# A change to a kernel

A Trainium2 kernel in Tile for eight cores. Each change is traced through the code before it is run; then its result is given, and at the end why.

## The inputs

From the reference program:

~~~python
D_MODEL = 1024
BATCH = 1
SEQ = 512
DEPTH = 1
ATTN_HEADS = 8
HEAD_DIM = 64
ATTN_WIDTH = ATTN_HEADS * HEAD_DIM
CONV_WIDTH = D_MODEL - ATTN_WIDTH
CONV_KERNEL = 31
D_FF = 2816
FFN_KERNEL = 3
BLOCK_Q = 128
IN_WIDTH = 3 * ATTN_WIDTH + 2 * CONV_WIDTH
EPS = 1e-6
MIX_WIDTH = D_MODEL
HG_HEADS = 4
HG_DK = 128
HG_DV = 128
HG_KEY_WIDTH = HG_HEADS * HG_DK
HG_VAL_WIDTH = HG_HEADS * HG_DV
HG_CHUNK = 64
ATT_HEADS = 8
ATT_KV_HEADS = 2
ATT_GROUP = ATT_HEADS // ATT_KV_HEADS
ATT_HD = 64
ATT_Q_WIDTH = ATT_HEADS * ATT_HD
ATT_KV_WIDTH = ATT_KV_HEADS * ATT_HD
WINDOW = 128
ATT_BLOCK = 128
HG_COLS = 2 * HG_KEY_WIDTH + 2 * HG_VAL_WIDTH
ATT_COLS = ATT_Q_WIDTH + 2 * ATT_KV_WIDTH
IN_COLS = HG_COLS + ATT_COLS
CONV_W = 3
_drawn_inputs = setup_float32
def setup_float32(seed=0):
    out = dict(first_inputs(seed))
    for name, value in second_inputs(seed + 1).items():
        if name != "x":
            out[name + "_2"] = value
    return out
def setup_float32(seed=0):
    import zlib
    import numpy as np
    out = dict(_drawn_inputs(seed))
    spreads = {}
    factors = {'norm1_g': 3.983,
     'q_norm_g': 8.0,
     'k_norm_g': 8.0,
     'conv_dw_b': 4.268,
     'conv_ln_g': 5.813,
     'conv_ln_b': 8.0,
     'norm2_g': 4.181,
     'ffn_dw_b': 8.0,
     'norm_mix_w_2': 3.323,
     'b_attn_2': 47.008,
     'hg_norm_w_2': 18.988,
     'sinks_2': 64.0,
     'norm_ffn_w_2': 12.406,
     'conv_b_2': 17.893,
     'final_norm_w_2': 22.957}
    for name, (base, spread) in spreads.items():
        noise = np.random.default_rng([zlib.crc32(name.encode()), seed]).standard_normal(out[name].shape)
        drawn = base * np.exp(spread * noise) if base else spread * noise
        out[name] = __import__('jax').numpy.asarray(drawn.astype(out[name].dtype))
    for name, factor in factors.items():
        out[name] = (out[name] * factor).astype(out[name].dtype)
    return out
def setup_inputs():
    return {k: jnp.asarray(v).astype(jnp.bfloat16) for k, v in setup_float32(0).items()}
~~~

## The kernel

This version passes the check below. Parts that the changes do not touch are left out, as marked.

~~~python
from contextlib import ExitStack
import concourse.bass as bass
from concourse import mybir
BF = mybir.dt.bfloat16
F32 = mybir.dt.float32
HF = mybir.dt.float16
ALU = mybir.AluOpType
ACTF = mybir.ActivationFunctionType
AX = mybir.AxisListType
ENG = mybir.EngineType
GROUPS = [list(range(8))]
EPS = 1e-6
NEG = -1.0e9
ALL8 = ("core_a", "core_b", "hbm")
TW = (128, 128, 96)
LO = slice(0, 64)
HI = slice(64, 128)
# ... lines 18 to 38 left out
def _body(tc, ins, outs):
# ... lines 40 to 42 left out
    vec = nc.vector
    pool = nc.gpsimd
    mm = nc.tensor.matmul
# ... lines 46 to 50 left out
    def all_gather(*pairs):
        exchange(*pairs, repeat="R p f -> S p R f")
    def all_to_all(dst, src):
        exchange((dst, src), rearrange="R p S f -> S p R f")
    def after(dma, ins):
        tc.add_manual_dep(dma.ins, ins.ins.name,
                          mybir.DependencyInfo(mybir.DependencyClass.Sync, mybir.DependencyReason.DATA), reason="weights behind the exchange")
# ... lines 58 to 64 left out
    ):
        def bank(name):
            return pm.tile([128, 512], F32, name=name, tag="mm")
        def small(name):
            return pq.tile([128, 512], F32, name=name, tag="sm")
        def tbank(name, dt):
            return ptp.tile([128, 1024], dt, name=name, tag="tp")
        ph1 = ExitStack()
        w1 = ph1.enter_context(tc.sbuf_pool(name="w1", bufs=1))
        x_sb = w1.tile([128, 4, 1024], BF, name="x_sb")
        xv = ins["x"][0].rearrange("(t p) d -> p t d", p=128)
        for t in range(4):
            nc.sync.dma_start(out=x_sb[:, t, :], in_=xv[:, t, :])
        pid = nc.sync.partition_id()
        rg = pid // 2
        cg = pid % 2
        kv = pid // 4
        nc.scalar.preload_act_table_set("natural_log_exp_and_others")
        vta = cst.tile([128, 128], BF, name="vta")
        vec.memset(vta[:], 0.0)
        vtb = cst.tile([128, 128], BF, name="vtb")
        vec.memset(vtb[:], 0.0)
# ... lines 87 to 90 left out
        qd(out=vta[0:8, :], in_=rows(ins["norm1_g"][0]))
        qd(out=vta[8:9, 0:64], in_=ins["q_norm_g"][:, :])
        qd(out=vta[8:9, 64:128], in_=ins["k_norm_g"][:, :])
        qd(out=vta[10:26, 0:64], in_=ins["conv_dw_w"][0, 0:31:2, :])
        qd(out=vta[10:25, 64:128], in_=ins["conv_dw_w"][0, 1:31:2, :])
        win = wts.tile([128, 8, 320], BF, name="win")
        for i, off in enumerate((1536, 2048, 0, 512, 1024)):
            nc.sync.dma_start(
                out=win[:, :, i * 64:(i + 1) * 64],
# ... lines 100 to 112 stand in the diff
            sp(out=rowc(r), in_=twice(ins[nm][:, :]))
        xo = wk.tile([128, 512], BF, name="xo")
        sp(out=xo[:], in_=ins["x"][0][bass.ds(rg * 128, 128), half])
# ... lines 116 to 128 stand in the diff
            sp(out=vtb[base + 9:base + 11, :], in_=ins[bn][0, 0:256].rearrange("(j p) -> j p", p=128))
            sp(out=vtb[base + 11:base + 12, 0:96], in_=ins[bn][:, 256:352])
        sp(out=vtb[72:74, :], in_=ins["lb_logits_2"][:, :])
        sp(out=vtb[74:75, 64:128], in_=ins["hg_norm_w_2"][:, :])
        sp(out=vtb[75:76, 0:64], in_=ins["b_attn_2"][:, bass.ds(pid * 64, 64)])
        sp(out=vtb[75:76, 64:128], in_=ins["b_attn_2"][:, bass.ds(kv * 64 + 512, 64)])
        bv = cst.tile([1, 64], BF, name="bv")
# ... lines 136 to 141 stand in the diff
                           fill=1.0, base=0, channel_multiplier=1)
        mhalf = cst.tile([128, 4], F32, name="mhalf")
        pool.memset(mhalf[:], -0.5)
        wz = cst.tile([128, 512], BF, name="wz")
        vec.memset(wz[:], 0.0)
        onesf = cst.tile([128, 128], F32, name="onesf")
        vec.memset(onesf[:], 1.0)
        ones = cst.tile([128, 128], BF, name="ones")
        vec.memset(ones[:], 1.0)
        bd = cst.tile([128, 128], BF, name="bd")
        vec.memset(bd[:], 0.0)
        vec.memset(bd[LO, 0:64], 1.0)
        vec.memset(bd[HI, 64:128], 1.0)
        hind = cst.tile([128, 2], F32, name="hind")
        vec.memset(hind[:], 0.0)
        vec.memset(hind[LO, 0:1], 1.0)
        vec.memset(hind[HI, 1:2], 1.0)
        eps_t = cst.tile([128, 1], F32, name="eps_t")
        vec.memset(eps_t[:], EPS)
        ident = cst.tile([128, 128], BF, name="ident")
        vec.tensor_copy(ident[:], identf[:])
        identh = cst.tile([128, 128], HF, name="identh")
        vec.tensor_copy(identh[:], identf[:])
        idst = cst.tile([128, 64], F32, name="idst")
        vec.tensor_copy(idst[LO, :], identf[LO, 0:64])
        vec.tensor_copy(idst[HI, :], identf[HI, 64:128])
        zer = cst.tile([128, 512], F32, name="zer")
        vec.memset(zer[:], 0.0)
        cpad = w1.tile([128, 544], HF, name="cpad")
        vec.memset(cpad[:], 0.0)
        msk1 = cst.tile([128, 128], BF, name="msk1")
# ... lines 173 to 175 left out
        msk2 = cst.tile([128, 256], BF, name="msk2")
        pool.memset(msk2[:], 0.0)
        pool.affine_select(out=msk2[:, 0:128], in_=msk2[:, 0:128], pattern=[[1, 128]], compare_op=ALU.is_gt,
                           fill=NEG, base=0, channel_multiplier=-1)
        pool.affine_select(out=msk2[:, 128:256], in_=msk2[:, 128:256], pattern=[[-1, 128]], compare_op=ALU.is_ge,
                           fill=NEG, base=0, channel_multiplier=1)
        tri = cst.tile([128, 128], F32, name="tri")
        pool.memset(tri[:], 1.0)
        pool.affine_select(out=tri[:], in_=tri[:], pattern=[[1, 128]], compare_op=ALU.is_ge,
# ... lines 185 to 197 stand in the diff
        act(junk2[:], x_sb[:, 0, :], ACTF.Square, accum_out=ssq[:, 0:1])
        act(junk2[:], x_sb[:, 1, :], ACTF.Square, accum_out=ssq[:, 1:2])
        act(junk2[:], x_sb[:, 3, :], ACTF.Square, accum_out=ssq[:, 3:4])
        vec.scalar_tensor_tensor(junk[:], x_sb[:, 2, :], 1.0, x_sb[:, 2, :], ALU.mult, ALU.mult, accum_out=ssq[:, 2:3])
        vec.tensor_copy(va[:], tpa[:, 0:128])
        def rsqrt(o, i, scale):
            act(o, i, ACTF.Ln, scale=scale, bias=eps_t[:])
            act(o, o, ACTF.Exp, scale=-0.5)
        def spread(cols, name, src=None):
            n = cols.shape[1]
            dg = wk.tile([128, n, 128], F32, name=name + "_dg", tag="dg", bufs=2)
            vec.tensor_tensor(dg[:], identf[:].unsqueeze(1).broadcast_to([128, n, 128]),
                              cols.unsqueeze(2).broadcast_to([128, n, 128]), ALU.mult)
            return dg[:].rearrange("p t r -> p (t r)")
        xg = w1.tile([128, 8, 512], HF, name="xg")
        ab_ps = bank("ab_ps")
        rstd1 = w1.tile([128, 4], F32, name="rstd1")
# ... lines 215 to 236 stand in the diff
                           va[:, 10:26].unsqueeze(2).broadcast_to([128, 16, 64]), ALU.mult)
        def row_rstd(ss, name):
            r = wk.tile([128, 4], F32, name=name)
            pool.tensor_scalar(r[:], ss, 1.0 / 1024, EPS, ALU.mult, ALU.add)
            pool.tensor_tensor(r[:], r[:], mhalf[:], ALU.pow)
            return r
        qk_ps = bank("qk_ps")
        for k in range(8):
            mm(qk_ps[:], lhsT=win[:, k, 128:256], rhs=xg[:, k, :], start=(k == 0), stop=(k == 7))
        ab = w1.tile([128, 512], F32, name="ab")
        vec.tensor_tensor(ab[:], ab_ps[:], rb1[:], ALU.mult)
        def sigmoid_exp(o, i):
            act(o, i, ACTF.Exp, scale=-1.0)
            act(o, o, ACTF.Ln, bias=1.0)
            act(o, o, ACTF.Exp, scale=-1.0)
        sgb = w1.tile([64, 512], F32, name="sgb")
        sigmoid_exp(sgb[:], ab[HI, :])
        qk = w1.tile([128, 512], F32, name="qk")
        vec.tensor_tensor(qk[:], qk_ps[:], rb1[:], ALU.mult)
        vec.tensor_tensor(cpad[LO, 30:542], ab[LO, :], sgb[:], ALU.mult)
        vec.tensor_copy(cpad[HI, 29:541], cpad[LO, 30:542])
        v_ps = bank("v_ps")
        for t in range(4):
            for k in range(8):
                mm(v_ps[:, t * 64:(t + 1) * 64], lhsT=xg[:, k, t * 128:(t + 1) * 128],
                   rhs=win[:, k, 256:320], start=(k == 0), stop=(k == 7))
        qks = w1.tile([128, 512], BF, name="qks")
        act(qks[:], qk[:], ACTF.Square)
        qss = small("qss")
        mm(qss[:], lhsT=bd[:], rhs=qks[:], start=True, stop=True)
# ... lines 267 to 278 left out
        vc = cst.tile([128, 3], F32, name="vc")
# ... lines 280 to 287 left out
        cvo = w1.tile([128, 256], F32, name="cvo")
        act(cvo[:], cv_ps[:, 0:256], ACTF.Identity, bias=vc[:, 0:1])
        csq = w1.tile([128, 256], F32, name="csq")
        pool.tensor_tensor(csq[:], cvo[:], cvo[:], ALU.mult)
        zs = {}
        def z_block(i):
            w = 128 * (i + 1)
            z = bank("z")
            mm(z[:, 0:w], lhsT=qT[:, i * 128:(i + 1) * 128], rhs=kT[:, 0:w], start=True, stop=False)
            mm(z[:, w - 128:w], lhsT=ident[:], rhs=msk1[:], start=False, stop=True)
            zs[i] = z
        aws = {}
        def sb_scan(i):
            w = 128 * (i + 1)
            sg = w1.tile([128, 512], F32, name="sg", tag="sg", bufs=2)
            act(sg[:, 0:w], zs[i][:, 0:w], ACTF.Sigmoid, scale=-0.125)
            pr = w1.tile([128, 513], F32, name="pr", tag="pr", bufs=3)
            pool.memset(pr[:, w:w + 1], 1.0)
            vec.tensor_tensor_scan(pr[:, 0:w][:, ::-1], sg[:, 0:w][:, ::-1], zer[:, 0:w], 1.0, ALU.mult, ALU.add)
            prs[i] = pr
        def sb_diff(i, eng):
            w = 128 * (i + 1)
            aws[i] = aw = w1.tile([128, 512], HF, name="aw", tag="aw", bufs=3)
            eng.tensor_tensor(aw[:, 0:w], prs[i][:, 1:w + 1], prs[i][:, 0:w], ALU.subtract)
        prs = {}
        at_ps = bank("at_ps")
        def av_block(i):
            w = 128 * (i + 1)
            tp = tbank("tpw", HF)
            for j in range(i + 1):
# ... lines 318 to 323 stand in the diff
        z_block(3)
        st_ps = small("st_ps")
        for c in range(2):
            mm(st_ps[:, c:4:2], lhsT=cvo[:, c * 128:(c + 1) * 128], rhs=hind[:], start=True, stop=True)
            mm(st_ps[:, 4 + c:8:2], lhsT=csq[:, c * 128:(c + 1) * 128], rhs=hind[:], start=True, stop=True)
        st = w1.tile([128, 8], F32, name="st")
        vec.tensor_copy(st[:], st_ps[:, 0:8])
        st_all = w1.tile([128, 8, 8], F32, name="st_all")
        all_gather((st_all[:], st[:]))
        sb_scan(3)
        sb_diff(3, pool)
        z_block(2)
        sb_scan(2)
# ... lines 337 to 351 stand in the diff
        vec.tensor_tensor(msq[:], ms[:, 4:8], msq[:], ALU.subtract)
        vec.tensor_scalar(msq[:], msq[:], 0.0, EPS, ALU.max, ALU.add)
        lrs = w1.tile([128, 4], F32, name="lrs")
# ... lines 355 to 362 stand in the diff
            for h in range(2):
# ... lines 364 to 384 stand in the diff
        act(p1[LO, :, 0, :], a4, ACTF.Copy)
        for h in range(2):
# ... lines 387 to 394 stand in the diff
        all_to_all(mx[:], pay1[:])
        def scaled(xt, gcol, name):
            t = wk.tile([128, 4, 128], F32, name=name, tag="xresg", bufs=2)
# ... lines 398 to 403 stand in the diff
        def residual(bk, res, resg, gcol, name, dt, final=False):
            xn = wk.tile([128, 4, 128], F32, name=name, tag="xres", bufs=3)
            sq = wk.tile([128, 4, 128], BF, name=name + "_sq", tag="n_sq")
            ss = small(name + "_ss")
            pays, evs = [], []
            for h in range(2):
                pays.append(wk.tile([128, 128 + h], F32, name=name + "_p%d" % h, tag="n_p%d" % h))
                evs.append(wk.tile([128, 8, 128 + h], F32, name=name + "_e%d" % h, tag="n_e%d" % h, bufs=2))
            p16 = [t[:].bitcast(dt) for t in pays]
            def pay(h):
                for k in range(2):
                    vec.scalar_tensor_tensor(p16[h][:, k * 128:(k + 1) * 128], bk[h][:, k * 128:(k + 1) * 128],
                                             vb[:, gcol + 2 * h + k:gcol + 2 * h + k + 1], resg[:, 2 * h + k, :], ALU.mult, ALU.add)
            def plain(h):
                vec.tensor_tensor(xn[:, 2 * h:2 * h + 2, :], bk[h][:, 0:256].rearrange("p (k t) -> p k t", k=2), res[:, 2 * h:2 * h + 2, :], ALU.add)
# ... lines 419 to 424 stand in the diff
            pay(1)
            vec.tensor_copy(pays[1][:, 128:129], ss[:, 0:1])
            all_gather((evs[0][:], pays[0][:]), (evs[1][:], pays[1][:]))
            return xn, [t[:].bitcast(dt) for t in evs], evs[1][:, :, 128]
        def row_sums(sv, name):
            s4 = wk.tile([128, 4], F32, name=name + "_s4")
            vec.tensor_tensor(s4[:], sv[:, 0:8:2], sv[:, 1:8:2], ALU.add)
            return row_rstd(s4[:], name + "_rs")
        def hblk(evs, n):
            h, c, k = n // 4, (n // 2) % 2, n % 2
            return c * 4 + h * 2 + k, evs[h][:, c:8:2, k * 128:(k + 1) * 128]
        marks_op = {}
        def out_proj(w, m, name):
            bk = []
            for h in range(2):
                ps = bank(name + "_ps")
                for d in range(2):
                    for r in range(8):
                        c = (2 * h + d) * 128
                        i = mm(ps[:, d * 128:(d + 1) * 128], lhsT=w[:, r, c:c + 128], rhs=m[:, r, :], start=(r == 0), stop=(r == 7))
                        marks_op.setdefault(name, i)
                bk.append(ps)
# ... lines 447 to 460 stand in the diff
            def gate_a(j, ps):
                w = TW[j]
                gs[j] = g = wk.tile([128, 514], F32, name=name + "_g", tag="ffn_g", bufs=3)
                pool.memset(g[:, 0:2], 0.0)
                vec.tensor_tensor(g[0:w, 2:514], ps, rb[0:w, :], ALU.mult)
                as_[j] = a0 = wk.tile([128, 512], F32, name=name + "_a0", tag="ffn_a", bufs=3)
                act(a0[0:w], g[0:w, 2:514], ACTF.Identity, scale=tapc(j, 2), bias=vb[0:w, vbase + 9 + j:vbase + 10 + j])
            def gate_b(j):
                w = TW[j]
                g, a0 = gs[j], as_[j]
                vec.scalar_tensor_tensor(a0[0:w], g[0:w, 1:513], tapc(j, 1), a0[0:w], ALU.mult, ALU.add)
                vec.scalar_tensor_tensor(a0[0:w], g[0:w, 0:512], tapc(j, 0), a0[0:w], ALU.mult, ALU.add)
                s = wk.tile([128, 512], F32, name=name + "_s", tag="ffn_s", bufs=2)
                act(s[0:w], a0[0:w], ACTF.Silu)
                s2 = wk.tile([128, 512], F32, name=name + "_s2", tag="ffn_s2", bufs=3)
                pool.tensor_tensor(s2[0:w], s[0:w], rb[0:w, :], ALU.mult)
                s2s[j] = s2
            def val(j, ps):
                w = TW[j]
                pay = wk.tile([128, 8, 128], dt, name=name + "_pay%d" % j, tag="f_pay%d" % j)
                pv = pay[0:w].rearrange("p (r s) t -> p r s t", s=2)
                r4 = lambda a: a.rearrange("p (r t) -> p r t", r=4)
                vec.tensor_tensor(pv[:, :, 0, :], r4(ps), r4(s2s[j][0:w]), ALU.mult)
                vec.tensor_copy(pv[:, :, 1, :], pv[:, :, 0, :])
                rc = wk.tile([128, 8, 128], dt, name=name + "_rc%d" % j, tag="f_rc%d" % j)
# ... lines 486 to 500 stand in the diff
            gate_a(2, g2)
            gate_b(1)
            gate_b(2)
            val(0, u0)
            u1 = up(480, 128, "_u1")
            val(1, u1)
            u2 = up(608, 96, "_u2")
            val(2, u2)
            bk = [bank(name + "_d%d" % h) for h in range(2)]
            def down(j, h, first, last):
                w = TW[j]
                for r in range(8):
                    for d in range(2):
                        c = (2 * h + d) * 128
                        mm(bk[h][:, d * 128:(d + 1) * 128], lhsT=wd[0:w, r, j, c:c + 128], rhs=rcs[j][0:w, r, :],
                           start=(first and r == 0 and d == 0), stop=(last and r == 7 and d == 1), skip_group_check=True)
            for j in range(3):
                for h in range(2):
                    down(j, h, j == 0, j == 2)
            return bk, marks
        bk1 = out_proj(wout, mx, "x1")
        x1, e1, sums1 = residual(bk1, xoT, xog, 0, "x1", HF)
# ... lines 523 to 528 stand in the diff
                           (448, rg * 128 - cg * 64 + 1088, 64), (512, pid * 64 + 1024, 64),
                           (576, kv * 64 + 2688, 64), (0, rg * 128, 128), (384, pid * 64 + 1536, 64)):
            after(sp(out=win2[:, :, lo:lo + n], in_=w2[:, bass.ds(off, n)].rearrange("(k p) c -> p k c", p=128)), mk1["up"])
        x2, e2, sums2 = residual(bkf, x1, x1g, 4, "x2", HF)
        _dump("x2", x2[:])
        ph2 = ExitStack()
        w2p = ph2.enter_context(tc.sbuf_pool(name="w2p", bufs=1, reuse_waits="tile"))
        def f32t(name, shape=(128, 512)):
            return w2p.tile(list(shape), F32, name=name)
        nc.scalar.preload_act_table_set("natural_log_exp_and_others")
        lbd = f32t("lbd", (128, 1))
        pool.tensor_tensor(lbd[:], vb[:, 72:73], vb[:, 73:74], ALU.subtract)
# ... lines 541 to 543 left out
        pool.tensor_scalar(oml[:], lb[:], -1.0, 1.0, ALU.mult, ALU.add)
        nml = f32t("nml", (128, 1))
        pool.tensor_scalar(nml[:], oml[:], -1.0, None, ALU.mult)
        sink = f32t("sink", (128, 1))
        pool.tensor_copy(sink[:], sink_b[:])
        qb8 = f32t("qb8", (128, 1))
        pool.tensor_scalar(qb8[:], vb[:, 75:76], 0.125, None, ALU.mult)
        vbl = w2p.tile([128, 4, 2, 128], HF, name="vbl")
        pool.memset(vbl[:], 0.0)
        ge = f32t("ge", (128, 8))
        pool.memset(ge[:], 0.0)
        bvp = small("bvp")
# ... lines 556 to 561 stand in the diff
                b, h = hblk(e2, s)
                marks[lo] = mm(ps.rearrange("p (r t) -> p r t", r=4), lhsT=win2[:, b, lo:lo + n], rhs=h, start=(s == 0), stop=(s == 7))
        hf_ps = bank("hf_ps")
        qk2_ps = bank("qk2_ps")
        proj2(128, 128, hf_ps[:], range(4))
        proj2(256, 128, qk2_ps[:], range(4))
        proj2(128, 128, hf_ps[:], range(4, 8))
        s42 = f32t("s42", (128, 4))
        vec.tensor_tensor(s42[:], sums2[:, 0:8:2], sums2[:, 1:8:2], ALU.add)
        rs2 = f32t("rs2", (128, 4))
        rsqrt(rs2[:], s42[:], 1.0 / 1024)
        rbd2 = spread(rs2[:], "m")
        rb2ps = small("rb2ps")
        mm(rb2ps[:], lhsT=onesf[:], rhs=rbd2, start=True, stop=True)
        proj2(256, 128, qk2_ps[:], range(4, 8))
        rb2 = f32t("rb2")
        act(rb2[:], rb2ps[:], ACTF.Copy)
        hfs = f32t("hfs")
        vec.tensor_tensor(hfs[:], hf_ps[:], rb2[:], ALU.mult)
# ... lines 581 to 583 left out
        vec.tensor_tensor(qks2[:], qk2_ps[:], rb2[:], ALU.mult)
        lnf = f32t("lnf")
        act(lnf[:], sf[:], ACTF.Ln, scale=oml[:], bias=lb[:])
        kk = f32t("kk")
        pool.tensor_scalar(kk[:], sf[:], nml[:], oml[:], ALU.mult, ALU.add)
        q2 = w2p.tile([64, 512], HF, name="q2")
        vec.tensor_scalar(q2[:], qks2[LO, :], 0.125, qb8[LO, :], ALU.mult, ALU.add)
        k2 = w2p.tile([64, 512], HF, name="k2")
        vec.tensor_scalar(k2[:], qks2[HI, :], vb[HI, 75:76], None, ALU.add)
        vn = w2p.tile([128, 4, 192], HF, name="vn")
# ... lines 594 to 599 stand in the diff
                   rhs=win2[:, c * 4 + h * 2 + k, 448:640], start=(s == 0), stop=(s == 7))
        for t in range(4):
            act(vn[:, t, :], vcol(t), ACTF.Copy, scale=rs2[:, t:t + 1])
        pool.tensor_tensor(vn[:, :, 128:192], vn[:, :, 128:192], bvb[:].unsqueeze(1).broadcast_to([128, 4, 64]), ALU.add)
# ... lines 604 to 621 stand in the diff
        bcf = bc[:].rearrange("p i l -> p (i l)")
        en = f32t("en")
        act(en[:], bcf, ACTF.Exp, scale=-1.0)
        ep = f32t("ep")
        act(ep[:], bcf, ACTF.Exp)
        gd = f32t("gd", (128, 7))
        pool.tensor_tensor(gd[:], cb[:, 1:8, 31], cb[:, 0:7, 31], ALU.subtract)
        act(ge[:, 0:7], gd[:], ACTF.Exp)
        ger = f32t("ger", (128, 64, 8))
# ... lines 631 to 643 stand in the diff
        for t in range(4):
# ... lines 645 to 654 stand in the diff
        for h in range(2):
            hv = hu[h][:].rearrange("p (v i) -> p i v", i=8)
            for t in range(4):
                mm(hv[:, 2 * t:2 * t + 2, :], lhsT=kn[:, t, :], rhs=vbl[:, t, :, h * 64:(h + 1) * 64], start=True, stop=True)
# ... lines 659 to 679 stand in the diff
            for i in (2 * t, 2 * t + 1):
                if i:
                    mm(o_ps[:, i * 64:(i + 1) * 64], lhsT=T[:, :, i - 1], rhs=qt[:, i * 64:(i + 1) * 64], start=False, stop=(i == 2 * t + 1))
        osq = w2p.tile([128, 512], BF, name="osq")
        act(osq[:], o_ps[:], ACTF.Square)
        pb = w2p.tile([128, 4, 256], HF, name="pb")
# ... lines 686 to 697 stand in the diff
        pT = w2p.tile([128, 1024], HF, name="pT")
        vec.tensor_copy(pT[:, 128:512], tp2[:, 128:512])
        vec.tensor_copy(pT[:, 512:1024], tp2[:, 512:1024])
        a2_ps = bank("a2_ps")
        for i in range(4):
            lo = 0 if i else 128
            for c in range(lo, 256, 128):
                mm(a2_ps[LO, i * 128:(i + 1) * 128], lhsT=vn[:, i - 1 + c // 128, 128:192], rhs=pT[:, i * 256 + c:i * 256 + c + 128],
# ... lines 706 to 719 stand in the diff
        wo2 = ins["w_out_2"][0]
        first = marks[256]
        after(sp(out=wout2[HI, :, :], in_=wo2[0:512, half].rearrange("(r p) c -> p r c", p=64)), first)
        after(sp(out=wout2[LO, :, :], in_=wo2[512:1024, half].rearrange("(r p) c -> p r c", p=64)), first)
        wup2 = wts.tile([128, 8, 704], BF, name="wup2", tag="wup")
        for i, nm_ in enumerate(("w_gate_2", "w_up_2")):
            after(sp(out=wup2[:, :, i * 352:(i + 1) * 352], in_=ins[nm_][0].rearrange("(k p) c -> p k c", p=128)), first)
        wdown2 = wts.tile([128, 8, 3, 512], BF, name="wdown2", tag="wdown")
        for j in range(3):
            load_down(wdown2, ins["w_down_2"][0], j, first)
        m2 = wk.tile([128, 8, 128], BF, name="m2")
        all_to_all(m2[:], pay2[:])
        x2g = scaled(x2, 8, "x2g")
        nc.scalar.preload_act_table_set("silu_and_others")
        warm(6)
        bk3 = out_proj(wout2, m2, "x3")
        x3, e3, sums3 = residual(bk3, x2, x2g, 8, "x3", BF)
        _dump("x3", x3[:])
        x3g = scaled(x3, 12, "x3g")
        bk4, _ = ffn(e3, sums3, wup2, wdown2, 60, "f2", BF)
        x4 = wk.tile([128, 4, 128], F32, name="x4", tag="xres", bufs=3)
# ... lines 741 to 769 stand in the diff
                else:
                    act(yo[:, 2 * r:2 * r + 2, :], y16[:, 2 * r:2 * r + 2, 0:256], ACTF.Copy, scale=rsf[:, r:r + 1])
            for c in range(2):
                sp(out=ov[h, :, :, c, :], in_=yo[:, c:8:2, :])
~~~

## The check

Each version is built for the chip and then run in the instruction-level simulator with its race detector on. The run must end, and the outputs must be finite and agree with the reference within bounds. A version can fail by a data race, a semaphore race, a deadlock, NaN or inf, wrong values, a read of memory that it has not written, or a refusal by the build. The simulator fills memory that was never written with NaN and refuses most reads of bytes that still belong to an earlier tile. Tile gives a tile its slot at its first write; tiles of one tag take their slots in the order in which the code first writes them, while other ready work may be reordered; a deadlock over slots is found when the kernel is built.

## Change 1, to the kernel above

~~~diff
--- before.py
+++ after.py
@@ -100,13 +100,6 @@
                 in_=ins["w_in"][0, :, bass.ds(pid * 64 + off, 64)].rearrange("(k p) c -> p k c", p=128))
         sp = nc.sync.dma_start
         half = bass.ds(cg * 512, 512)
-        wout = wts.tile([128, 8, 512], BF, name="wout", tag="wout")
-        sp(out=wout[LO, :, :], in_=ins["w_out"][0][0:512, half].rearrange("(r p) c -> p r c", p=64))
-        sp(out=wout[HI, :, :], in_=ins["w_out"][0][512:1024, half].rearrange("(r p) c -> p r c", p=64))
-        wup = wts.tile([128, 8, 704], BF, name="wup", tag="wup")
-        for i in range(2):
-            sp(out=wup[:, :, i * 352:(i + 1) * 352],
-               in_=ins["w_up"][0, :, bass.ds(pid * 352 + i * 2816, 352)].rearrange("(k p) c -> p k c", p=128))
         vtc = cst.tile([3, 128], BF, name="vtc")
         rowc = lambda r: vtc[r:r + 1, :].rearrange("o (h c) -> o h c", h=2)
         for r, nm in enumerate(("conv_dw_b", "conv_ln_g", "conv_ln_b")):
@@ -116,13 +109,6 @@
         for i, nm in enumerate(("norm2_g", "norm_mix_w_2", "norm_ffn_w_2")):
             sp(out=vtb[4 * i:4 * i + 4, :], in_=rows(ins[nm][0][half]))
         sp(out=vtb[12:16, :], in_=rows(ins["final_norm_w_2"][half]))
-        def load_down(t, src, j, gate):
-            w = TW[j]
-            d = sp(out=t[0:w, :, j, :], in_=src[:, half].rearrange("(r q) c -> q r c", q=352)[j * 128:j * 128 + w, :, :])
-            if gate is not None:
-                after(d, gate)
-        wdown = wts.tile([128, 8, 3, 512], BF, name="wdown", tag="wdown")
-        load_down(wdown, ins["w_down"][0], 0, None)
         for base, wn, bn in ((48, "ffn_dw_w", "ffn_dw_b"), (60, "conv_w_2", "conv_b_2")):
             for j, w in enumerate(TW):
                 sp(out=vtb[base + 3 * j:base + 3 * j + 3, 0:w], in_=ins[wn][0, :, j * 128:j * 128 + w])
@@ -136,6 +122,19 @@
         sp(out=bv[:], in_=ins["b_attn_2"][:, bass.ds(kv * 64 + 640, 64)])
         sink_b = cst.tile([128, 1], BF, name="sink_b")
         sp(out=sink_b[:], in_=ins["sinks_2"][0:1, 0:1].broadcast_to([128, 1]))
+        wout = wts.tile([128, 8, 512], BF, name="wout", tag="wout")
+        sp(out=wout[LO, :, :], in_=ins["w_out"][0][0:512, half].rearrange("(r p) c -> p r c", p=64))
+        sp(out=wout[HI, :, :], in_=ins["w_out"][0][512:1024, half].rearrange("(r p) c -> p r c", p=64))
+        wup = wts.tile([128, 8, 704], BF, name="wup", tag="wup")
+        for i in range(2):
+            sp(out=wup[:, :, i * 352:(i + 1) * 352],
+               in_=ins["w_up"][0, :, bass.ds(pid * 352 + i * 2816, 352)].rearrange("(k p) c -> p k c", p=128))
+        def load_down(t, src, j, gate):
+            w = TW[j]
+            d = sp(out=t[0:w, :, j, :], in_=src[:, half].rearrange("(r q) c -> q r c", q=352)[j * 128:j * 128 + w, :, :])
+            if gate is not None:
+                after(d, gate)
+        wdown = wts.tile([128, 8, 3, 512], BF, name="wdown", tag="wdown")
         identf = cst.tile([128, 128], F32, name="identf")
         pool.memset(identf[:], 0.0)
         pool.affine_select(out=identf[:], in_=identf[:], pattern=[[-1, 128]], compare_op=ALU.not_equal,
@@ -185,13 +184,21 @@
                            fill=0.0, base=0, channel_multiplier=-1)
         pool.memset(tri[LO, 64:128], 0.0)
         def warm(n):
-            ps = tbank("warm", BF)[:].bitcast(F32)
+            ps = small("warm")
             for _ in range(n):
-                mm(ps[:, 0:512], lhsT=wz[:, 0:128], rhs=wz[:], start=True, stop=True)
+                mm(ps[:], lhsT=wz[:, 0:128], rhs=wz[:], start=True, stop=True)
         warm(15)
         va = cst.tile([128, 128], F32, name="va")
-        tpa = tbank("tpa", BF)
+        tpa = small("tpa")[:].bitcast(BF)
+        tpx = {}
+        def x_transpose(k):
+            tpx[k] = tp = (tbank("tpx", BF)[:] if k % 3 == 0 else bank("tpx")[:].bitcast(BF))
+            for t in range(4):
+                nc.tensor.transpose(tp[:, t * 128:(t + 1) * 128], x_sb[:, t, k * 128:(k + 1) * 128], ident[:])
+        x_transpose(0)
+        x_transpose(1)
         nc.tensor.transpose(tpa[:, 0:128], vta[:], ident[:])
+        x_transpose(2)
         ssq = w1.tile([128, 4], F32, name="ssq")
         junk = w1.tile([128, 1024], BF, name="junk", tag="sg", bufs=2)
         junk2 = w1.tile([128, 1024], BF, name="junk2", tag="sg", bufs=2)
@@ -215,22 +222,20 @@
         rbp = small("rbp")
         rb1 = w1.tile([128, 512], F32, name="rb1")
         for k in range(8):
-            tp = tbank("tpx", BF)
-            for t in range(4):
-                nc.tensor.transpose(tp[:, t * 128:(t + 1) * 128], x_sb[:, t, k * 128:(k + 1) * 128], ident[:])
+            tp = tpx[k]
             if k == 1:
                 rsqrt(rstd1[:], ssq[:], 1.0 / 1024)
             if k % 3 == 1:
                 act(xg[:, k, :], tp[:, 0:512], ACTF.Copy, scale=va[:, k:k + 1])
             else:
                 vec.tensor_scalar(xg[:, k, :], tp[:, 0:512], va[:, k:k + 1], None, ALU.mult)
-            if k:
-                mm(ab_ps[:], lhsT=win[:, k - 1, 0:128], rhs=xg[:, k - 1, :], start=(k == 1), stop=False)
-            if k == 3:
+            if k + 3 < 8:
+                x_transpose(k + 3)
+            mm(ab_ps[:], lhsT=win[:, k, 0:128], rhs=xg[:, k, :], start=(k == 0), stop=(k == 7))
+            if k == 1:
                 rbd = spread(rstd1[:], "rb1")
             if k == 5:
                 mm(rbp[:], lhsT=onesf[:], rhs=rbd, start=True, stop=True)
-        mm(ab_ps[:], lhsT=win[:, 7, 0:128], rhs=xg[:, 7, :], start=False, stop=True)
         act(rb1[:], rbp[:], ACTF.Copy)
         cdg = w1.tile([128, 16, 64], BF, name="cdg")
         pool.tensor_tensor(cdg[:], idst[:].unsqueeze(1).broadcast_to([128, 16, 64]),
@@ -318,6 +323,7 @@
                 nc.tensor.transpose(tp[:, j * 128:(j + 1) * 128], aws[i][:, j * 128:(j + 1) * 128], identh[:])
             awT = w1.tile([128, 512], HF, name="awT", tag="awT", bufs=2)
             act(awT[:, 0:w], tp[:, 0:w], ACTF.Copy)
+            warm(1)
             for j in range(i + 1):
                 mm(at_ps[LO, i * 128:(i + 1) * 128], lhsT=v1[:, j, :], rhs=awT[:, j * 128:(j + 1) * 128],
                    start=(j == 0), stop=(j == i))
@@ -337,15 +343,11 @@
         sb_diff(2, pool)
         z_block(1)
         sb_scan(1)
-        vb = cst.tile([128, 128], F32, name="vb")
-        tpb = tbank("tpb", BF)
-        nc.tensor.transpose(tpb[:, 0:128], vtb[:], ident[:])
-        act(vb[:], tpb[:, 0:128], ACTF.Copy)
         z_block(0)
         ms = w1.tile([128, 8], F32, name="ms")
         got_stats = vec.tensor_reduce(ms[:], st_all[:].rearrange("p r c -> p c r"), axis=AX.X, op=ALU.add)
+        load_down(wdown, ins["w_down"][0], 0, got_stats)
         load_down(wdown, ins["w_down"][0], 1, got_stats)
-        load_down(wdown, ins["w_down"][0], 2, got_stats)
         msq = w1.tile([128, 4], F32, name="msq")
         vec.tensor_scalar(ms[:], ms[:], 1.0 / 512, None, ALU.mult)
         vec.tensor_tensor(msq[:], ms[:, 0:4], ms[:, 0:4], ALU.mult)
@@ -355,8 +357,6 @@
         pool.tensor_tensor(lrs[:], msq[:], mhalf[:], ALU.pow)
         lgm = spread(ms[:, 0:4], "lgm")
         sb_diff(1, vec)
-        sb_scan(0)
-        sb_diff(0, vec)
         av_block(3)
         ln_ps = bank("ln_ps")
         def ln_spread(s, lg):
@@ -364,21 +364,18 @@
                 mm(ln_ps[h * 64:h * 64 + 64, s * 256:(s + 1) * 256], lhsT=onesf[:, 0:64], rhs=lg[:, h * 256:(h + 1) * 256], start=True, stop=True)
         ln_spread(0, lgm)
         lgr = spread(lrs[:], "lgr")
+        sb_scan(0)
+        sb_diff(0, vec)
         av_block(2)
         ln_spread(1, lgr)
         av_block(1)
-        xoT = wk.tile([128, 4, 128], F32, name="xoT", tag="xres", bufs=3)
-        tpo = tbank("tpo", BF)
-        for k in range(4):
-            nc.tensor.transpose(tpo[:, k * 128:(k + 1) * 128], xo[:, k * 128:(k + 1) * 128], ident[:])
-        act(xoT[:].rearrange("p k t -> p (k t)"), tpo[:, 0:512], ACTF.Copy)
         av_block(0)
         lx = w1.tile([128, 256], F32, name="lx")
         vec.tensor_tensor(lx[:], cvo[:], ln_ps[:, 0:256], ALU.subtract)
         vec.tensor_tensor(lx[:], lx[:], ln_ps[:, 256:512], ALU.mult)
+        sgc = w1.tile([128, 256], F32, name="sgc")
+        act(sgc[:], lx[:], ACTF.Sigmoid, scale=vc[:, 1:2], bias=vc[:, 2:3])
         vec.tensor_scalar(lx[:], lx[:], vc[:, 1:2], vc[:, 2:3], ALU.mult, ALU.add)
-        sgc = w1.tile([128, 256], F32, name="sgc")
-        act(sgc[:], lx[:], ACTF.Sigmoid)
         pay1 = wk.tile([128, 8, 128], HF, name="pay1")
         p1 = pay1[:].rearrange("p (r s) t -> p r s t", s=2)
         a4 = at_ps[LO, :].rearrange("p (r t) -> p r t", r=4)
@@ -387,8 +384,7 @@
             p = slice(h * 64, h * 64 + 64)
             vec.tensor_tensor(p1[HI, 2 * h:2 * h + 2, 0, :], lx[p].rearrange("p (r t) -> p r t", r=2),
                               sgc[p].rearrange("p (r t) -> p r t", r=2), ALU.mult)
-        vec.tensor_copy(p1[LO, :, 1, :], p1[LO, :, 0, :])
-        vec.tensor_copy(p1[HI, :, 1, :], p1[HI, :, 0, :])
+        vec.tensor_copy(p1[:, :, 1, :], p1[:, :, 0, :])
         _dump("pay1", pay1[:])
         ph1.close()
         mx = wk.tile([128, 8, 128], HF, name="mx1")
@@ -398,6 +394,15 @@
             for k in range(4):
                 act(t[:, k, :], xt[:, k, :], ACTF.Copy, scale=vb[:, gcol + k:gcol + k + 1])
             return t
+        vb = cst.tile([128, 128], F32, name="vb")
+        tpb = tbank("tpb", BF)
+        nc.tensor.transpose(tpb[:, 0:128], vtb[:], ident[:])
+        act(vb[:], tpb[:, 0:128], ACTF.Copy)
+        xoT = wk.tile([128, 4, 128], F32, name="xoT", tag="xres", bufs=3)
+        tpo = tbank("tpo", BF)
+        for k in range(4):
+            nc.tensor.transpose(tpo[:, k * 128:(k + 1) * 128], xo[:, k * 128:(k + 1) * 128], ident[:])
+        act(xoT[:].rearrange("p k t -> p (k t)"), tpo[:, 0:512], ACTF.Copy)
         xog = scaled(xoT, 0, "xog")
         nc.scalar.preload_act_table_set("silu_and_others")
         warm(6)
@@ -419,6 +424,7 @@
                 act(sq[:, 2 * h:2 * h + 2, :], xn[:, 2 * h:2 * h + 2, :], ACTF.Square)
                 for k in range(2):
                     mm(ss[:, 0:1], lhsT=sq[:, 2 * h + k, :], rhs=ones[:, 0:1], start=(h + k == 0), stop=(h + k == 2))
+            warm(2)
             pay(0)
             plain(0)
             plain(1)
@@ -447,14 +453,14 @@
             return bk
         def ffn(evs, sums, wu, wd, vbase, name, dt):
             marks = {}
-            def up(lo, w, nm, mid=None):
-                ps = bank(name + nm)
-                for n in range(8):
-                    if n == 4 and mid is not None:
-                        mid()
+            def up_part(ps, lo, w, steps):
+                for n in steps:
                     b, h = hblk(evs, n)
                     i = mm(ps[0:w].rearrange("p (r t) -> p r t", r=4), lhsT=wu[:, b, lo:lo + w], rhs=h, start=(n == 0), stop=(n == 7))
                     marks.setdefault("up", i)
+            def up(lo, w, nm):
+                ps = bank(name + nm)
+                up_part(ps, lo, w, range(8))
                 return ps[0:w]
             gs, as_, s2s, rcs = {}, {}, {}, {}
             tapc = lambda j, t: vb[0:TW[j], vbase + 3 * j + t:vbase + 3 * j + t + 1]
@@ -486,15 +492,19 @@
                 all_to_all(rc[0:w], pay[0:w])
                 rcs[j] = rc
             warm(4)
-            g0 = up(0, 128, "_g0")
+            g0, g1 = bank(name + "_g0"), bank(name + "_g1")
+            up_part(g0, 0, 128, range(4))
+            up_part(g1, 128, 128, range(4))
             rs = row_sums(sums, name)
             rbd = spread(rs[:], name)
+            up_part(g0, 0, 128, range(4, 8))
+            up_part(g1, 128, 128, range(4, 8))
             rbps = small(name + "_rbp")
-            g1 = up(128, 128, "_g1", lambda: mm(rbps[:], lhsT=onesf[:], rhs=rbd, start=True, stop=True))
+            mm(rbps[:], lhsT=onesf[:], rhs=rbd, start=True, stop=True)
             rb = wk.tile([128, 512], F32, name=name + "_rb", tag="rb")
             act(rb[:], rbps[:], ACTF.Copy)
-            gate_a(0, g0)
-            gate_a(1, g1)
+            gate_a(0, g0[:])
+            gate_a(1, g1[:])
             g2 = up(256, 96, "_g2")
             u0 = up(352, 128, "_u0")
             gate_b(0)
@@ -523,6 +533,7 @@
         _dump("x1", x1[:])
         x1g = scaled(x1, 4, "x1g")
         bkf, mk1 = ffn(e1, sums1, wup, wdown, 48, "f1", HF)
+        load_down(wdown, ins["w_down"][0], 2, mk1["up"])
         win2 = wts.tile([128, 8, 640], BF, name="win2")
         w2 = ins["w_in_2"][0]
         for lo, off, n in ((128, rg * 128 + 512, 128), (256, pid * 64 + 2048, 64), (320, kv * 64 + 2560, 64),
@@ -556,6 +567,7 @@
         mm(bvp[:, 0:64], lhsT=ones[0:1, :], rhs=bv[:], start=True, stop=True)
         bvb = f32t("bvb", (128, 64))
         act(bvb[:], bvp[:, 0:64], ACTF.Copy)
+        warm(2)
         marks = {}
         def proj2(lo, n, ps, steps):
             for s in steps:
@@ -594,6 +606,13 @@
         vn_ps = [bank("vn_ps0"), bank("vn_ps1")]
         vcol = lambda t: vn_ps[t // 2][:, (t % 2) * 192:(t % 2) * 192 + 192]
         for t in range(4):
+            if t == 2:
+                zb = [bank("z2a"), bank("z2b")]
+                for i in range(4):
+                    z = zb[i // 2][:, (i % 2) * 256:(i % 2) * 256 + 256]
+                    lo = 0 if i else 128
+                    mm(z[:, lo:256], lhsT=q2[:, i * 128:(i + 1) * 128], rhs=k2[:, i * 128 - 128 + lo:i * 128 + 128], start=True, stop=False)
+                    mm(z[:, lo:256], lhsT=ident[:], rhs=msk2[:, lo:256], start=False, stop=True)
             for s in range(8):
                 h, c, k = s // 4, (s // 2) % 2, s % 2
                 mm(vcol(t), lhsT=e2[h][:, 2 * t + c, k * 128:(k + 1) * 128],
@@ -604,18 +623,17 @@
         for h in range(2):
             p = slice(h * 64, h * 64 + 64)
             pool.tensor_copy(vbl[p, :, h, :], vn[p, :, 0:128])
+        mxs = f32t("mxs", (128, 4))
+        nm = f32t("nm", (128, 4))
+        sm = f32t("sm", (128, 4))
+        es = f32t("es", (128, 4))
+        rd = f32t("rd", (128, 4))
+        vec.reduce_max(mxs[:, 0:1], zb[0][:, 128:256], axis=AX.X)
+        vec.reduce_max(mxs[:, 1:2], zb[0][:, 256:512], axis=AX.X)
         cb = f32t("cb", (128, 8, 64))
         vec.tensor_tensor_scan(cb[:].rearrange("p i l -> p (i l)"), lnf[:], zer[:], 0.0, ALU.add, ALU.add)
         hq_ps = bank("hq_ps")
         proj2(0, 128, hq_ps[:], range(8))
-        zb = [bank("z2a"), bank("z2b")]
-        for i in range(4):
-            z = zb[i // 2][:, (i % 2) * 256:(i % 2) * 256 + 256]
-            lo = 0 if i else 128
-            mm(z[:, lo:256], lhsT=q2[:, i * 128:(i + 1) * 128], rhs=k2[:, i * 128 - 128 + lo:i * 128 + 128], start=True, stop=False)
-            mm(z[:, lo:256], lhsT=ident[:], rhs=msk2[:, lo:256], start=False, stop=True)
-        gp_ps = bank("gp_ps")
-        proj2(384, 64, gp_ps[HI, :], range(8))
         bc = f32t("bc", (128, 8, 64))
         vec.tensor_tensor(bc[:], cb[:], cb[:, :, 31:32].broadcast_to([128, 8, 64]), ALU.subtract)
         vec.tensor_scalar(bc[:], bc[:], 42.0, -42.0, ALU.min, ALU.max)
@@ -631,13 +649,8 @@
         pool.tensor_copy(ger[:], ge[:].unsqueeze(1).broadcast_to([128, 64, 8]))
         rbe = f32t("rbe")
         pool.tensor_tensor(rbe[:], ep[:], rb2[:], ALU.mult)
-        mxs = f32t("mxs", (128, 4))
-        nm = f32t("nm", (128, 4))
-        sm = f32t("sm", (128, 4))
-        es = f32t("es", (128, 4))
-        rd = f32t("rd", (128, 4))
-        vec.reduce_max(mxs[:, 0:1], zb[0][:, 128:256], axis=AX.X)
-        vec.reduce_max(mxs[:, 1:2], zb[0][:, 256:512], axis=AX.X)
+        vec.reduce_max(mxs[:, 2:4], zb[1][:].rearrange("p (i s) -> p i s", i=2), axis=AX.X)
+        vec.tensor_scalar(nm[:], mxs[:], sink[:], -1.0, ALU.max, ALU.mult)
         kt = w2p.tile([128, 512], BF, name="kt")
         vec.tensor_tensor(kt[:], kk[:], en[:], ALU.mult)
         tpk = tbank("tpk", BF)
@@ -645,10 +658,6 @@
             nc.tensor.transpose(tpk[:, t * 128:(t + 1) * 128], kt[:, t * 128:(t + 1) * 128], ident[:])
         kn = w2p.tile([128, 4, 128], BF, name="kn")
         act(kn[:].rearrange("p t c -> p (t c)"), tpk[:, 0:512], ACTF.Copy)
-        vec.reduce_max(mxs[:, 2:4], zb[1][:].rearrange("p (i s) -> p i s", i=2), axis=AX.X)
-        vec.tensor_scalar(nm[:], mxs[:], sink[:], -1.0, ALU.max, ALU.mult)
-        gs = f32t("gs")
-        vec.tensor_tensor(gs[HI, :], gp_ps[HI, :], rb2[HI, :], ALU.mult)
         qt = w2p.tile([128, 512], BF, name="qt")
         vec.scalar_tensor_tensor(qt[:], hq_ps[:], 128.0 ** -0.5, rbe[:], ALU.mult, ALU.mult)
         hu = [bank("hu0"), bank("hu1")]
@@ -659,21 +668,26 @@
         sc_ps = bank("sc_ps")
         for t in range(4):
             mm(sc_ps[:, t * 128:(t + 1) * 128], lhsT=kt[:, t * 128:(t + 1) * 128], rhs=qt[:, t * 128:(t + 1) * 128], start=True, stop=True)
+        gp_ps = bank("gp_ps")
+        proj2(384, 64, gp_ps[HI, :], range(8))
         T = w2p.tile([128, 128, 8], BF, name="T")
         for h in range(2):
             vec.tensor_tensor_scan(T[:, h * 64:(h + 1) * 64, :].rearrange("p v i -> p (v i)"), hu[h][:],
                                    ger[:].rearrange("p v i -> p (v i)"), 0.0, ALU.add, ALU.mult)
+        gs = f32t("gs")
+        vec.tensor_tensor(gs[HI, :], gp_ps[HI, :], rb2[HI, :], ALU.mult)
         p2 = f32t("p2", (128, 4, 256))
         for i in range(4):
             lo = 0 if i else 128
             act(p2[:, i, lo:256], zb[i // 2][:, (i % 2) * 256 + lo:(i % 2) * 256 + 256], ACTF.Exp, bias=nm[:, i:i + 1], accum_out=sm[:, i:i + 1])
         act(es[:], nm[:], ACTF.Exp, bias=sink[:])
+        vec.tensor_tensor(rd[:], sm[:], es[:], ALU.add)
+        vec.reciprocal(rd[:], rd[:])
         scm = w2p.tile([128, 4, 128], BF, name="scm")
         vec.tensor_tensor(scm[:], sc_ps[:].rearrange("p (t c) -> p t c", t=4), tri[:].unsqueeze(1).broadcast_to([128, 4, 128]), ALU.mult)
         sgl = f32t("sgl")
         sigmoid_exp(sgl[HI, :], gs[HI, :])
-        vec.tensor_tensor(rd[:], sm[:], es[:], ALU.add)
-        vec.reciprocal(rd[:], rd[:])
+        pool.tensor_tensor(sgl[HI, :], sgl[HI, :], gs[HI, :], ALU.mult)
         o_ps = bank("o_ps")
         for t in range(4):
             mm(o_ps[:, t * 128:(t + 1) * 128], lhsT=vn[:, t, 0:128], rhs=scm[:, t, :], start=True, stop=False)
@@ -686,12 +700,12 @@
         for i in range(4):
             lo = 0 if i else 128
             vec.tensor_scalar(pb[:, i, lo:256], p2[:, i, lo:256], rd[:, i:i + 1], None, ALU.mult)
+        so_ps = small("so_ps")
+        mm(so_ps[:], lhsT=ones[:], rhs=osq[:], start=True, stop=True)
         tp2 = tbank("tp2", HF)
         for i in range(4):
             for c in range(0 if i else 128, 256, 128):
                 nc.tensor.transpose(tp2[:, i * 256 + c:i * 256 + c + 128], pb[:, i, c:c + 128], identh[:])
-        so_ps = small("so_ps")
-        mm(so_ps[:], lhsT=ones[:], rhs=osq[:], start=True, stop=True)
         orr = f32t("orr")
         act(orr[HI, :], so_ps[HI, :], ACTF.Ln, scale=1.0 / 128, bias=eps_t[HI, :])
         act(orr[HI, :], orr[HI, :], ACTF.Exp, scale=-0.5)
@@ -706,14 +720,12 @@
                    start=(c == lo), stop=(c == 128))
         og = f32t("og")
         vec.scalar_tensor_tensor(og[HI, :], o_ps[HI, :], vb[HI, 74:75], sgl[HI, :], ALU.mult, ALU.mult)
-        vec.tensor_tensor(og[HI, :], og[HI, :], gs[HI, :], ALU.mult)
         pay2 = wk.tile([128, 8, 128], BF, name="pay2")
         pv2 = pay2[:].rearrange("p (r s) t -> p r s t", s=2)
         q4 = lambda a: a.rearrange("p (r t) -> p r t", r=4)
         vec.tensor_tensor(pv2[HI, :, 0, :], q4(og[HI, :]), q4(orr[HI, :]), ALU.mult)
         act(pv2[LO, :, 0, :], q4(a2_ps[LO, :]), ACTF.Copy)
-        vec.tensor_copy(pv2[HI, :, 1, :], pv2[HI, :, 0, :])
-        vec.tensor_copy(pv2[LO, :, 1, :], pv2[LO, :, 0, :])
+        vec.tensor_copy(pv2[:, :, 1, :], pv2[:, :, 0, :])
         _dump("pay2", pay2[:])
         ph2.close()
         wout2 = wts.tile([128, 8, 512], BF, name="wout2", tag="wout")
@@ -741,29 +753,44 @@
         sq4 = wk.tile([128, 4, 128], BF, name="sq4", tag="n_sq")
         y4 = wk.tile([128, 4, 128], BF, name="y4")
         ss4 = small("ss4")
-        yrs, yes = [], []
-        tpy = tbank("tpy", BF)
-        for h in range(2):
-            s = slice(2 * h, 2 * h + 2)
-            yrs.append(wk.tile([128, 129 - h], F32, name="yr%d" % h))
-            yes.append(wk.tile([128, 8, 129 - h], F32, name="ye%d" % h, tag="n_e%d" % (1 - h), bufs=2))
+        nc.scalar.preload_act_table_set("natural_log_exp_and_others")
+        yrs = [wk.tile([128, 256], BF, name="yr%d" % h) for h in range(2)]
+        yes = [wk.tile([128, 8, 256], BF, name="ye%d" % h, tag="n_e%d" % h, bufs=2) for h in range(2)]
+        ysum = wk.tile([128, 1], F32, name="ysum")
+        ysums = wk.tile([128, 8, 1], F32, name="ysums")
+        tpys = [tbank("tpy", BF) for h in range(2)]
+        def y_part(h):
             for k in (2 * h, 2 * h + 1):
                 vec.scalar_tensor_tensor(y4[:, k, :], bk4[h][:, (k % 2) * 128:(k % 2) * 128 + 128], vb[:, 12 + k:13 + k], x3g[:, k, :], ALU.mult, ALU.add)
+        def y_send(h):
+            for k in range(2):
+                nc.tensor.transpose(tpys[h][:, k * 128:(k + 1) * 128], y4[:, 2 * h + k, :], ident[:])
+            if h:
+                act(yrs[h][:], tpys[h][:, 0:256], ACTF.Copy)
+            else:
+                vec.tensor_copy(yrs[h][:], tpys[h][:, 0:256])
+        def x4_part(h):
+            s = slice(2 * h, 2 * h + 2)
             vec.tensor_tensor(x4[:, s, :], bk4[h][:, 0:256].rearrange("p (k t) -> p k t", k=2), x3[:, s, :], ALU.add)
             act(sq4[:, s, :], x4[:, s, :], ACTF.Square)
             for k in (2 * h, 2 * h + 1):
-                nc.tensor.transpose(tpy[:, k * 128:(k + 1) * 128], y4[:, k, :], ident[:])
                 mm(ss4[:, 0:1], lhsT=sq4[:, k, :], rhs=ones[:, 0:1], start=(k == 0), stop=(k == 3))
+        y_part(0)
+        x4_part(0)
+        y_send(0)
+        x4_part(1)
+        y_part(1)
+        vec.tensor_copy(ysum[:], ss4[:, 0:1])
+        y_send(1)
         _dump("x4", x4[:])
-        vec.tensor_copy(yrs[0][:].bitcast(BF)[:, 0:256], tpy[:, 0:256])
-        vec.tensor_copy(yrs[0][:, 128:129], ss4[:, 0:1])
-        act(yrs[1][:].bitcast(BF), tpy[:, 256:512], ACTF.Copy)
-        all_gather((yes[0][:], yrs[0][:]), (yes[1][:], yrs[1][:]))
-        rsf = row_sums(yes[0][:, :, 128], "fin")
+        all_gather((yes[0][:], yrs[0][:]), (ysums[:], ysum[:]), (yes[1][:], yrs[1][:]))
+        rsf = wk.tile([128, 4], F32, name="rsf")
+        vec.tensor_tensor(rsf[:], ysums[:, 0:8:2, 0], ysums[:, 1:8:2, 0], ALU.add)
+        rsqrt(rsf[:], rsf[:], 1.0 / 1024)
         ov = out[0].rearrange("(r p) (c h f) -> h p r c f", p=128, c=2, h=2)
         for h in range(2):
             yo = wk.tile([128, 8, 256], BF, name="yo%d" % h, tag="f_yo%d" % h)
-            y16 = yes[h][:].bitcast(BF)
+            y16 = yes[h][:]
             for r in range(4):
                 if r < 3:
                     vec.tensor_scalar(yo[:, 2 * r:2 * r + 2, :], y16[:, 2 * r:2 * r + 2, 0:256], rsf[:, r:r + 1], None, ALU.mult)
~~~

### Trace

1. The diff, hunk by hunk.
- Hunks 1-3: `wout`, `wup`, `load_down` and `wdown` move below the small loads. The call `load_down(wdown, ins["w_down"][0], 0, None)` goes.
- Hunk 4: `warm` and `tpa` use tag "sm". `x_transpose` puts tpx 0, 3, 6 in tag "tp" and the others in "mm".
- Hunk 5: the `ab_ps` loop takes block k in trip k; `spread` moves to k == 1.
- Hunks 6-8: `warm(1)` joins `av_block`; `vb` leaves; `load_down` for j = 0 and 1 hangs on `got_stats`, and j = 2 leaves; `sb_scan(0)` moves later.
- Hunks 9-12: `xoT` leaves; `sgc` gets scale and bias; the `p1` copies merge; `vb` and `xoT` return before `scaled`; `residual` gains `warm(2)`.
- Hunks 13-15: `up_part` splits g0 and g1; `load_down(wdown, ..., 2, mk1["up"])` appears after `ffn`.
- Hunks 16-25: `warm(2)`; the `zb` matmuls and maxima move earlier; `gp_ps`, `gs`, `rd` move; `sgl` is multiplied by `gs` on GpSimd; the pay2 copies merge.
- Hunk 26: the final gather sends two BF payloads and one F32 sum, with `rsqrt` for `rsf`.

2. Transposes. `x_transpose(0)`, `(1)`, `(2)` run before the loop, and trip k calls `x_transpose(k + 3)` while k is below 5. Trip 0 reads `tpx[0]` and makes 3; trip 4 reads `tpx[4]` and makes 7; trips 5 to 7 make none. Each index has been written before its read. `bank("tpx")[:].bitcast(BF)` gives 1024 bf16 columns, of which four transposes fill 512, and the type matches `x_sb`. `x_sb` and `ident` are both written above.

3. Does the accumulation in `ab_ps` still open and close once? Trip 0 has start=(k == 0) and trip 7 has stop=(k == 7), eight steps with matching `win[:, k, 0:128]` and `xg[:, k, :]`. No other group shares that tile. Closed. `rstd1` is formed at k == 1 just above `spread(rstd1[:], "rb1")`, and the broadcast matmul reads `rbd` at k == 5.

4. Who writes `vb` before its first read? The first printed reader after the move is `scaled(xoT, 0, "xog")`, and `act(vb[:], tpb[:, 0:128], ACTF.Copy)` now stands just above it. The conv section uses `vc`, a different tile. `xoT` is likewise filled above that call, so the move holds.

5. The Sigmoid now computes sigmoid(scale * lx + bias) from `vc[:, 1:2]` and `vc[:, 2:3]`, and it precedes the in-place `vec.tensor_scalar(lx[:], ...)`. The Trainium skill's ScalarE page gives func(scale * in + bias), so the value is the same, and Tile orders the overwrite behind the read.

6. Down weights. `wdown` is [128, 8, 3, 512], with one third-axis index per j. The printed writes for it are now:
- `load_down(wdown, ins["w_down"][0], 0, got_stats)`
- `load_down(wdown, ins["w_down"][0], 1, got_stats)`
- `load_down(wdown, ins["w_down"][0], 2, mk1["up"])`, placed after `bkf, mk1 = ffn(e1, sums1, wup, wdown, 48, "f1", HF)`.

7. Is j = 2 read inside that `ffn` call? Its tail runs `for j in range(3): for h in range(2): down(j, h, j == 0, j == 2)`. By hand: j = 0 reads `wd[0:128, r, 0, c:c + 128]`, j = 1 reads index 1, and j = 2 reads `wd[0:96, r, 2, c:c + 128]` for r from 0 to 7 and c from 0 to 384. All these matmuls are traced before `ffn` returns, and only then is the j = 2 DMA traced.

8. Could the scheduler put the DMA first? Tile draws its dependences from the order of the trace: a read traced before a write makes the write wait for the read. The DMA therefore waits on the six-partial `down` chain's j = 2 reads, and the manual edge to `mk1["up"]`, the first up matmul, adds only a lower bound. No schedule places the load before the read. The gate could not have been named any earlier, since `mk1` is what `ffn` returns, and this is why the call sits too late.

9. Could an earlier write have filled those bytes? The old version wrote index 2 at `load_down(wdown, ins["w_down"][0], 2, got_stats)`, and that line is removed. Nothing printed memsets `wdown`. `wdown2` has the same tag but is a later tile, first written after phase 2. So the 96 partitions by 8 by 512 bf16 values of index 2 are unwritten at the read, in every core. The simulator's fill there is NaN, and it would flow into `bk[h]` and then x2.

10. Remaining places. The `g0` and `g1` groups are in separate banks, each with start at n == 0 and stop at n == 7. The moved `zb` matmuls read `q2` and `k2`, written above, and `msk2`. `mxs`, `nm` and `sm` are created before their uses. `pool.tensor_tensor(sgl[HI, :], sgl[HI, :], gs[HI, :], ALU.mult)` has SBUF operands only, legal on GpSimd, and `gs` was filled by VectorE before it.

11. Tag "sm" now holds `ss` and the `warm(2)` tile in `residual`; the pool's buffer count is left out. Even with one slot the warm matmuls would wait only for `vec.tensor_copy(pays[1][:, 128:129], ss[:, 0:1])`, which needs `bk` and `ss`, both produced by earlier PE work. No cycle is formed. In the final part `ye%d` takes 8 * 256 * 2 = 4096 bytes, within the tag's slot. The code of `exchange` is left out, so its treatment of mixed types cannot be judged.

12. Weighing. The j = 2 read in the first `ffn` is certain on every schedule and comes ahead of the final gather. The forecast is a failure on a read of never-written memory; NaN in the outputs would be its consequence, and might be the form in which it is reported.

Verdict before the run: it reads memory that it has not written, or goes out of bounds (chance of passing: 3 in 100).

### Result

The version read memory that it had not written, or went out of bounds.

~~~text
concourse.bass_interp.WorkerFailure: Worker process crashed during simulation: 1 (exit code 1), 2 (exit code 1), 3 (exit code 1), 4 (exit code 1), 5 (exit code 1), 6 (exit code 1), 8 (exit code 1)
Worker 1 raised RuntimeError: Attempt to read data for sbuf tensor wdown_174 (id: 16) accessed memory that's uninitialized
(The other workers' errors are in this exception's `raised`, and on stderr.)
~~~

## Trying a fix

Steps 6, 7 and 9 found this. Worker 1's `wdown_174` is the suffixed `wdown`; 174 and id 16 are labels, and 1 to 6 and 8 are workers. Index 2 must be loaded before `ffn`; gating on `marks_op["x1"]` keeps it late without needing `mk1`.

~~~diff
--- before.py
+++ after.py
@@ -533,6 +533,6 @@
         _dump("x1", x1[:])
         x1g = scaled(x1, 4, "x1g")
+        load_down(wdown, ins["w_down"][0], 2, marks_op["x1"])
         bkf, mk1 = ffn(e1, sums1, wup, wdown, 48, "f1", HF)
-        load_down(wdown, ins["w_down"][0], 2, mk1["up"])
         win2 = wts.tile([128, 8, 640], BF, name="win2")
         w2 = ins["w_in_2"][0]
~~~

The load is now traced before the `down` matmuls, so Tile makes the j = 2 reads wait for it, and `out_proj` has already filled `marks_op["x1"]`. The gate needs only earlier work, so it closes no cycle, and no space is added. What remains is a second fault hidden by the first, such as the left-out slot counts or `exchange` with mixed types in the last gather. Chance of passing: 86 in 100.

The patched version passed the check.

The pass confirms that index 2 is now written before `down` reads it; the patched version was not run on a chip. The patch cures the fault. "must be loaded before `ffn`" is too strict: before the j = 2 reads inside it suffices. The load may now start once the first x1 projection matmul is done, beside `residual`'s gather; its wait for `mk1["up"]` is given up. `wdown2` needs no mending.

## Why change 1 failed

Tile draws dependences from the order of the trace, so outside a loop only a write traced before a read can supply it; the manual edge here adds a wait and no data. Before the change, index 2 was loaded on `got_stats`, far above `ffn`, and `down` waited for it. On a chip (not run) the matmuls would multiply whatever those SBUF bytes held, so the result could not be relied on there either.

The trace in hindsight. The forecast was right. Steps 7 to 9 decided it, apart from the sentences of steps 8 and 9 named below.

Step 1: "Hunk 26: the final gather"; the diff has 24 hunks, so that is hunk 24, and "Hunks 16-25" are 16 to 23.

Step 8: "could not have been named any earlier"; `marks.setdefault("up", i)` sets it at the first up matmul, inside `ffn` and before `down`. Another gate, `marks_op["x1"]`, exists before the call, and the patched version uses it.

Step 9: "it would flow into `bk[h]`"; the simulator refused the read.

Step 11: "the warm matmuls would wait only for" the `ss` copy; `warm(2)` precedes `plain(0)`, which first writes `ss`, so with one slot `ss` waits for warm. That no cycle is formed still holds.

The left-out `exchange` was not judged; the passing run of the patched version settles that doubt in the simulator.

To carry over. When a load is moved to hang on a marker that a function returns, check whether that same function already reads the loaded bytes; the ordering edge delays the load but does not put it before the reads.
